# Rescheduling the early sample-key units: later one-hot turns, bias matmuls and row transposes, with new low-part placement on VectorE and GpSimd

A Trainium2 kernel in raw Bass, reviewed for correctness before it was run.

## The reference

~~~python
import math
import jax, jax.numpy as jnp
from jax import lax
import numpy as np
D_MODEL = 2048
BATCH = 1
SEQ = 256
DEPTH = 1
DEC_BATCH = 8
DEC_SEQ = 4
PAST_LEN = 2048
PAGE_SIZE = 128
N_HEADS = 8
HEAD_DIM = 128
ATTN_WIDTH = N_HEADS * HEAD_DIM
IDX_HEADS = 16
IDX_DIM = 64
TOPK_MAX = 256
CONV_WIDTH = D_MODEL // 2
CONV_K = 3
D_FF = 4 * D_MODEL
N_BUCKETS = 32
MAX_DISTANCE = 128
Q_BLOCK = 64
EPS = 1e-6
SPLITS = (ATTN_WIDTH, ATTN_WIDTH, ATTN_WIDTH,
          IDX_HEADS * IDX_DIM, IDX_DIM, IDX_HEADS,
          CONV_WIDTH, CONV_WIDTH, CONV_WIDTH,
          D_MODEL, D_MODEL)
N_IN = sum(SPLITS)
kernel_name = "hybrid_dsa_shortconv_gated_step"
def rmsnorm(x, g):
    xf = x.astype(jnp.float32)
    y = xf * lax.rsqrt(jnp.mean(xf * xf, axis=-1, keepdims=True) + EPS)
    return (y * g.astype(jnp.float32)).astype(x.dtype)
def rel_bucket(n):
    n = jnp.maximum(n, 0)
    max_exact = N_BUCKETS // 2
    nf = jnp.maximum(n, max_exact).astype(jnp.float32)
    large = max_exact + (jnp.log(nf / max_exact) / math.log(MAX_DISTANCE / max_exact)
                         * (N_BUCKETS - max_exact)).astype(jnp.int32)
    large = jnp.minimum(large, N_BUCKETS - 1)
    return jnp.where(n < max_exact, n, large)
def split_proj(h, w_in):
    B, T = h.shape[:2]
    p = h @ w_in
    pieces, off = [], 0
    for w in SPLITS:
        pieces.append(p[..., off:off + w])
        off += w
    q, k, v, qi, ki, wi, cx, cb, cc, ga, gb = pieces
    q = q.reshape(B, T, N_HEADS, HEAD_DIM)
    k = k.reshape(B, T, N_HEADS, HEAD_DIM)
    v = v.reshape(B, T, N_HEADS, HEAD_DIM)
    qi = qi.reshape(B, T, IDX_HEADS, IDX_DIM)
    return q, k, v, qi, ki, wi, cx, cb, cc, ga, gb
def indexer_topk(qi, wi, ki, q_pos, topk):
    s = jnp.einsum('bthd,bsd->bths', qi.astype(jnp.float32), ki.astype(jnp.float32)) * (IDX_DIM ** -0.5)
    score = jnp.einsum('bths,bth->bts', jax.nn.relu(s), wi.astype(jnp.float32) * (IDX_HEADS ** -0.5))
    key_pos = jnp.arange(ki.shape[1])
    adm = key_pos[None, None, :] <= q_pos[None, :, None]
    score = jnp.where(adm, score, -jnp.inf)
    _, idx = lax.top_k(score, topk)
    valid = idx <= q_pos[None, :, None]
    return idx, valid
def sparse_attend(q, k_sel, v_sel, idx, valid, q_pos, rel_bias):
    logits = jnp.einsum('bthd,btkhd->bthk', q.astype(jnp.float32), k_sel.astype(jnp.float32)) * (HEAD_DIM ** -0.5)
    bias = rel_bias.astype(jnp.float32)[rel_bucket(q_pos[None, :, None] - idx)]
    logits = logits + jnp.moveaxis(bias, -1, 2)
    logits = jnp.where(valid[:, :, None, :], logits, -jnp.inf)
    p = jax.nn.softmax(logits, axis=-1)
    out = jnp.einsum('bthk,btkhd->bthd', p, v_sel.astype(jnp.float32))
    return out.astype(q.dtype)
def prompt_attention(q, k, v, qi, ki, wi, rel_bias):
    B, T = q.shape[:2]
    topk = min(TOPK_MAX, T // 4)
    nb = T // Q_BLOCK
    bidx = jnp.arange(B)[:, None, None]
    def block(args):
        qb, qib, wib, pos = args
        idx, valid = indexer_topk(qib, wib, ki, pos, topk)
        ks = k[bidx, idx]
        vs = v[bidx, idx]
        return sparse_attend(qb, ks, vs, idx, valid, pos, rel_bias)
    def to_blocks(a):
        return jnp.moveaxis(a.reshape((B, nb, Q_BLOCK) + a.shape[2:]), 1, 0)
    pos = jnp.arange(T).reshape(nb, Q_BLOCK)
    out = lax.map(block, (to_blocks(q), to_blocks(qi), to_blocks(wi), pos))
    return jnp.moveaxis(out, 0, 1).reshape(B, T, N_HEADS, HEAD_DIM)
def sample_attention(q, k_new, v_new, qi, ki_new, wi, cache_k, cache_v, cache_kidx, page_table, rel_bias):
    DB, T = q.shape[:2]
    n_pages = page_table.shape[1]
    ps = cache_k.shape[1]
    past = n_pages * ps
    topk = min(TOPK_MAX, (past + T) // 4)
    ki_past = cache_kidx[page_table].reshape(DB, past, IDX_DIM)
    ki_all = jnp.concatenate([ki_past.astype(ki_new.dtype), ki_new], axis=1)
    q_pos = past + jnp.arange(T)
    idx, valid = indexer_topk(qi, wi, ki_all, q_pos, topk)
    bidx = jnp.arange(DB)[:, None, None]
    in_past = (idx < past)[..., None, None]
    pidx = jnp.minimum(idx, past - 1)
    phys = page_table[bidx, pidx // ps]
    off = pidx % ps
    nidx = jnp.clip(idx - past, 0, T - 1)
    ks = jnp.where(in_past, cache_k[phys, off].astype(k_new.dtype), k_new[bidx, nidx])
    vs = jnp.where(in_past, cache_v[phys, off].astype(v_new.dtype), v_new[bidx, nidx])
    return sparse_attend(q, ks, vs, idx, valid, q_pos, rel_bias)
def causal_conv(u, prev, conv_w):
    T = u.shape[1]
    full = jnp.concatenate([prev.astype(u.dtype), u], axis=1)
    y = sum(conv_w[j] * full[:, j:j + T] for j in range(CONV_K))
    return y, full[:, -(CONV_K - 1):]
def mix_out(attn, conv_y, cb, ga, gb, w_pa, w_pb, w_o):
    B, T = attn.shape[:2]
    a = attn.reshape(B, T, ATTN_WIDTH) @ w_pa
    c = (cb * conv_y) @ w_pb
    m = jax.nn.sigmoid(ga) * a + jax.nn.sigmoid(gb) * c
    return m @ w_o
def mlp(h, w1, w2):
    return jnp.square(jax.nn.relu(h @ w1)) @ w2
def setup_inputs(seed: int = 0) -> dict:
    key = jax.random.key(seed)
    ks = jax.random.split(key, 20)
    n_pages = PAST_LEN // PAGE_SIZE
    n_pool = (DEC_BATCH * n_pages * 5) // 4
    nrm = lambda k, shape, scale: jax.random.normal(k, shape, jnp.float32) * scale
    page_table = jax.random.permutation(ks[0], n_pool)[:DEC_BATCH * n_pages].reshape(DEC_BATCH, n_pages).astype(jnp.int32)
    return {
        "x_prompt": nrm(ks[1], (BATCH, SEQ, D_MODEL), 1.0),
        "x_sample": nrm(ks[2], (DEC_BATCH, DEC_SEQ, D_MODEL), 1.0),
        "cache_k": nrm(ks[3], (DEPTH, n_pool, PAGE_SIZE, N_HEADS, HEAD_DIM), 1.0),
        "cache_v": nrm(ks[4], (DEPTH, n_pool, PAGE_SIZE, N_HEADS, HEAD_DIM), 1.0),
        "cache_kidx": nrm(ks[5], (DEPTH, n_pool, PAGE_SIZE, IDX_DIM), 1.0),
        "state_conv": nrm(ks[6], (DEPTH, DEC_BATCH, CONV_K - 1, CONV_WIDTH), 1.0),
        "page_table": page_table,
        "rel_bias": nrm(ks[7], (N_BUCKETS, N_HEADS), 0.1),
        "norm_mix_g": 1.0 + nrm(ks[8], (DEPTH, D_MODEL), 0.01),
        "w_in": nrm(ks[9], (DEPTH, D_MODEL, N_IN), D_MODEL ** -0.5),
        "conv_w": nrm(ks[10], (DEPTH, CONV_K, CONV_WIDTH), CONV_K ** -0.5),
        "w_pa": nrm(ks[11], (DEPTH, ATTN_WIDTH, D_MODEL), ATTN_WIDTH ** -0.5),
        "w_pb": nrm(ks[12], (DEPTH, CONV_WIDTH, D_MODEL), CONV_WIDTH ** -0.5),
        "w_o": nrm(ks[13], (DEPTH, D_MODEL, D_MODEL), D_MODEL ** -0.5),
        "norm_mlp_g": 1.0 + nrm(ks[14], (DEPTH, D_MODEL), 0.01),
        "w_mlp_in": nrm(ks[15], (DEPTH, D_MODEL, D_FF), D_MODEL ** -0.5),
        "w_mlp_out": nrm(ks[16], (DEPTH, D_FF, D_MODEL), D_FF ** -0.5),
        "norm_final_g": 1.0 + nrm(ks[17], (D_MODEL,), 0.01),
    }
def reference(x_prompt, x_sample, cache_k, cache_v, cache_kidx, state_conv, page_table, rel_bias,
              norm_mix_g, w_in, conv_w, w_pa, w_pb, w_o, norm_mlp_g, w_mlp_in, w_mlp_out, norm_final_g):
    xp, xs = x_prompt, x_sample
    kp_l, vp_l, kip_l, sp_l, ks_l, vs_l, kis_l, ss_l = [], [], [], [], [], [], [], []
    for l in range(DEPTH):
        hp = rmsnorm(xp, norm_mix_g[l])
        qp, kp, vp, qip, kip, wip, cxp, cbp, ccp, gap, gbp = split_proj(hp, w_in[l])
        ap = prompt_attention(qp, kp, vp, qip, kip, wip, rel_bias)
        up = ccp * cxp
        zero_prev = jnp.zeros((up.shape[0], CONV_K - 1, CONV_WIDTH), up.dtype)
        yconv_p, sp = causal_conv(up, zero_prev, conv_w[l])
        xp = xp + mix_out(ap, yconv_p, cbp, gap, gbp, w_pa[l], w_pb[l], w_o[l])
        xp = xp + mlp(rmsnorm(xp, norm_mlp_g[l]), w_mlp_in[l], w_mlp_out[l])
        hs = rmsnorm(xs, norm_mix_g[l])
        qs, kn, vn, qis, kin, wis, cxs, cbs, ccs, gas, gbs = split_proj(hs, w_in[l])
        a_s = sample_attention(qs, kn, vn, qis, kin, wis, cache_k[l], cache_v[l], cache_kidx[l], page_table, rel_bias)
        us = ccs * cxs
        yconv_s, ss = causal_conv(us, state_conv[l], conv_w[l])
        xs = xs + mix_out(a_s, yconv_s, cbs, gas, gbs, w_pa[l], w_pb[l], w_o[l])
        xs = xs + mlp(rmsnorm(xs, norm_mlp_g[l]), w_mlp_in[l], w_mlp_out[l])
        kp_l.append(kp); vp_l.append(vp); kip_l.append(kip); sp_l.append(sp)
        ks_l.append(kn); vs_l.append(vn); kis_l.append(kin); ss_l.append(ss)
    y_prompt = rmsnorm(xp, norm_final_g)
    y_sample = rmsnorm(xs, norm_final_g)
    k_prompt = jnp.stack(kp_l)
    v_prompt = jnp.stack(vp_l)
    kidx_prompt = jnp.stack(kip_l)
    conv_prompt = jnp.stack(sp_l)
    k_sample = jnp.stack(ks_l)
    v_sample = jnp.stack(vs_l)
    kidx_sample = jnp.stack(kis_l)
    conv_sample = jnp.stack(ss_l)
    return (y_prompt, y_sample, k_prompt, v_prompt, kidx_prompt, conv_prompt,
            k_sample, v_sample, kidx_sample, conv_sample)
_drawn_inputs = setup_inputs
def setup_inputs(seed=0):
    import zlib
    import numpy as np
    out = dict(_drawn_inputs(seed))
    spreads = {}
    factors = {'rel_bias': 42.596,
     'norm_mix_g': 3.937,
     'norm_mlp_g': 37.381,
     'norm_final_g': 31.854,
     'cache_k': 4.249,
     'cache_v': 4.803,
     'cache_kidx': 4.708}
    for name, (base, spread) in spreads.items():
        noise = np.random.default_rng([zlib.crc32(name.encode()), seed]).standard_normal(out[name].shape)
        drawn = base * np.exp(spread * noise) if base else spread * noise
        out[name] = __import__('jax').numpy.asarray(drawn.astype(out[name].dtype))
    for name, factor in factors.items():
        out[name] = (out[name] * factor).astype(out[name].dtype)
    return out
~~~

## The kernel before

This version passed the check below.

Parts that the change does not touch are left out, as marked.

~~~python
from contextlib import ExitStack
import concourse.bass as bass
from concourse import mybir
ALU = mybir.AluOpType
ACT = mybir.ActivationFunctionType
F32 = mybir.dt.float32
I32 = mybir.dt.int32
F32R = mybir.dt.float32r
U32 = mybir.dt.uint32
AX_X = mybir.AxisListType.X
P = 128
D = 2048
KT = D // P
SEQ = 256
DB, DT = 8, 4
NS = DB * DT
TOK = SEQ + NS
H, HD = 8, 128
AW = H * HD
IH, ID = 16, 64
CW = 1024
CT = CW // P
DFF = 4 * D
PAST, PS = 2048, 128
NPG = PAST // PS
POOL = DB * NPG * 5 // 4
TOPK = 256
TOPP = 64
NB = 32
UNITS = TOPK // 4
NEG = -3.0e38
MARK = -3.3e38
CUT = -3.2e38
OFF = -1.0e30
EPS = 1e-6
QKS = float(HD) ** -0.5
BUCKET_LO = list(range(17)) + [19, 21, 24, 27, 31, 35, 40, 46, 52, 59, 67, 77, 87, 99, 113]
CK = 8
CN = 256
RING = 4
TW = 384
RK = 5
# ... lines 43 to 47 left out
NIN = GB0 + D
KW = ID + IH
SEGS = [QI0, Q0, K0, V0, CX0, CC0, CB0]
CONST_P = [("ident", P), ("rs", 4 * P), ("rall", P), ("s32", NS), ("b4", P), ("ok4", 4),
           ("iota", NPG), ("tpos", 1), ("nd", DT), ("lo", NB), ("npos", DT), ("par", 1), ("sel", 4)]
CONST_E = [("onehot", TW), ("amask", DB * P), ("causal", 3 * P), ("pgsel", P), ("r8", 1)]
KP, VP = 15, 31
AP0 = VP + 1
NEWKEY = 35
SHARED = range(5, 60, 2)
TOPS_AT = (6, 9, 12, 15, 18, 21)
RAW = 3
PICK = 1
Y_PIECES = ((0, 512), (512, 1024), (1024, D))
XT_PIECES = ((0, 2), (2, 4), (4, 8), (8, 12), (12, 16))
def unit_end(n):
    return 8 * KP + (3 + 19 * n // 5) // 2
def dve_low(u):
    p, j = divmod(u, 8)
    return p < 2 or u == 8 * KP + 4 or KP < p < VP and j in (2, 6) or VP <= p < VP + 8 and j % 2 == 1
def dve_lows(end):
    return sum(dve_low(u) for u in range(end))
def offsets(layout):
    at, out = 0, {}
    for name, n in layout:
        out[name] = (at, n)
        at += n
    return out, at
CP, CPW = offsets(CONST_P)
CE, CEW = offsets(CONST_E)
class Chain:
    def __init__(self, eng, sem):
# ... lines 80 to 91 left out
def build(nc, I, O):
    with ExitStack() as ctx:
        place = {}
        top = [-(-nc.sbuf_base // 64) * 64]
        def sb(name, shape, dt=F32, at=None):
# ... lines 97 to 101 left out
            place[name] = at
            return nc.alloc_sbuf_tensor_at(name, shape, dt, offset=at)
        def view(t, a, shape, parts=P):
            n = 1
# ... lines 106 to 108 left out
            if len(shape) == 1:
                return v
            names = "abcd"[:len(shape)]
            return v.rearrange(f"p ({' '.join(names)}) -> p {' '.join(names)}", **dict(zip(names, shape)))
        wring = sb("wring", [P, RING, CK, CN])
        xT = sb("xT", [P, KT, TOK])
        hA = sb("hA", [P, KT, TOK])
        zB = sb("zB", [P, KT, TOK])
        G = sb("G", [P, 2 * KT * TOK])
        qT = sb("qT", [P, H, TOK])
        kT = sb("kT", [P, H, TOK])
        uv = sb("uv", [P, CT * (SEQ + 2) + CT * DB * 6])
        kv = sb("kv", [P, RK, AW])
        knrep = sb("knrep", [P, AW])
        vnrep = sb("vnrep", [P, AW])
        scw = sb("scw", [P, PAST + 4])
        lg = sb("lg", [P, UNITS + 1, H])
# ... lines 126 to 159 left out
        XH, XL = sb("XH", [P, KT, TOK], F32R, at=place["qT"]), sb("XL", [P, KT, TOK], F32R, at=place["uv"])
        YH, YL = sb("YH", [P, KT, TOK], F32R, at=place["hA"]), sb("YL", [P, KT, TOK], F32R, at=place["G"] + 4 * KT * TOK)
        WH = sb("WH", [P, 2, CK, CN], F32R, at=place["wring"] + 2 * 4 * CK * CN)
        WL = sb("WL", [P, 2, CK, CN], F32R, at=place["uv"] + 4 * KT * TOK)
        raw = [wring[:, i // 2, CK // 2 * (i % 2):CK // 2 * (i % 2) + CK // 2, :] for i in range(4)]
        VH = sb("VH", [P, 4, 2, CN], F32R, at=place["wring"] + 2 * 4 * CK * CN)
        VL = sb("VL", [P, 4, 2, CN], F32R, at=place["wring"] + 3 * 4 * CK * CN)
# ... lines 167 to 190 left out
        GA, GB = view(G, 0, [KT, TOK]), view(G, KT * TOK, [KT, TOK])
# ... lines 192 to 221 left out
        smx, smt = lps[0][0:H, 0:P], lps[0][0:H, P:P + NS]
        def const(name, rows=P):
            where, t = (CP, cp) if name in CP else (CE, ce)
            a, n = where[name]
            return t[0:rows, a:a + n]
        PM = ctx.enter_context(nc.psum_tensor("PM", [P, 8, 512], F32))
        S = {n: ctx.enter_context(nc.semaphore(n)) for n in (
# ... lines 229 to 243 left out
        ld = [ctx.enter_context(nc.semaphore(f"weights_in{i}")) for i in range(RING)]
        ks = [ctx.enter_context(nc.semaphore(f"rows_in{i}")) for i in range(RK)]
        pages_in = [ctx.enter_context(nc.semaphore(f"pages_in{i}")) for i in range(DB)]
        xt_in = [ctx.enter_context(nc.semaphore(f"xt_in{i}")) for i in range(len(XT_PIECES))]
        scratch = nc.dram_tensor("bias_scratch", [H, P * (TW + 1)], F32, kind="Internal").ap()
        NPAIR = 4 * len(SEGS) + 16
        UNIT = 8
        C_MIX = UNIT * NPAIR
        C_WO = C_MIX + 16
        C_MLP = C_WO + 16
# ... lines 254 to 264 left out
        def evac_done(eng, n):
            eng.wait_ge(S["win_evac"], n - min(max(n - 20, 0), 4))
            if n > 20:
                eng.wait_ge(S["cc_evac"], min(n - 20, 4))
        block = ctx.enter_context(nc.Block())
        @block.sync
# ... lines 271 to 337 left out
        def _(pe):
            def bank(i, a=0, n=512, rows=P, r0=0):
                return PM[r0:r0 + rows, i, a:a + n]
            def transpose(out, in_):
                n = in_.shape[0]
                return pe.transpose(out, in_, cp[0:n, 0:n])
            def win_half(p, half, after=None):
                if half == 0 and p >= 2:
                    evac_done(pe, p - 1)
                for j in range(4):
# ... lines 348 to 362 left out
                    if after is not None:
                        after(j)
            def pairs(first, end):
                for p in range(first, end):
                    win_half(p, 0)
# ... lines 368 to 379 left out
            def wide(base, rhs, done, n0, before, m0, norm=None, relu=None, last=False):
                def turn(t, first, sums=False):
                    for i in range(4):
                        if sums and i == 1:
# ... lines 384 to 553 left out
            def samples(j):
                if j == 0:
# ... lines 556 to 559 left out
                    pe.wait_ge(S["pscore_relu"], IH)
                elif j == 1:
                    ask(0)
                    for i in range(DB):
                        m = pe.matmul(bank(3, 256 + DT * i, DT, ID), qs2[0:ID, i].rearrange("p h t -> p (h t)"),
                                      kiT[0:ID, SEQ + DT * i:SEQ + DT * i + DT], start=True, stop=True)
                    m.then_inc(S["snew_done"], 1)
                elif j == 2:
                    for b in range(1, DB):
                        ask(b)
# ... lines 570 to 580 left out
            prompt_scores(12)
            win_half(4, 0, samples)
            win_half(4, 1)
            bias_table()
            pe.wait_ge(S["scomb_added"], 9)
            pairs(5, 8)
            win_half(8, 0)
            pe.wait_ge(S["win_evac"], 8)
            pe.wait_ge(S["ptw_read"], 1)
            for quad in range(2):
                for i in range(4):
                    m = transpose(bank(4 + quad, i * P, P, NS), qT[:, 4 * quad + i, SEQ:TOK])
                m.then_inc(S["qn_turned"], 1)
            win_half(8, 1)
            pe.wait_ge(S["qn_copied"], 2)
            pe.wait_ge(S["tab_copied"], 1)
            for half in range(2):
                pe.matmul(bank(6 + half), const("rall", NS), qn[:, 512 * half:512 * half + 512],
                          start=True, stop=True).then_inc(S["q_wide"], 1)
            pairs(9, KP - 1)
            def picked(j):
                if j == 0:
                    pe.wait_ge(S["comb_ready"], 1)
                    pe.matmul(bank(4, 0, TOPK), const("rall", NS), comb[:, 0:UNITS, :].rearrange("p u s -> p (u s)"),
                              start=True, stop=True).then_inc(S["spread_done"], 1)
            win_half(KP - 1, 0, picked if PICK == 0 else None)
            win_half(KP - 1, 1, picked if PICK == 1 else None)
            def oneb_turn(g):
                pe.wait_ge(S["oneb_ready"], g + 1)
                if g >= 2:
                    pe.wait_ge(S["oneb_copied"], g - 1)
                for i in range(4):
                    m = transpose(bank(4 + g % 2, i * P, P), scw[:, (4 * g + i) * P:(4 * g + i) * P + P])
                m.then_inc(S["oneb_turned"], 1)
            win_half(KP, 0)
            win_half(KP, 1)
            oneb_turn(0)
            win_half(KP + 1, 0)
            oneb_turn(1)
            oneb_turn(2)
            win_half(KP + 1, 1)
            oneb_turn(3)
            def bias_at(j):
                if j == 0:
                    pe.wait_ge(S["oneb_copied"], 4)
                    pe.wait_ge(S["rbk_ready"], 5)
                    pe.matmul(bank(4, 0, 4), const("rall", NS), comb[:, UNITS, :],
                              start=True, stop=True).then_inc(S["spread_done"], 1)
                for g in range(*((0, 3), (3, 8), (8, 13), (13, 16))[j]):
                    m = pe.matmul(bank(5, 4 * H * g, 4 * H), onebT[:, g * P:g * P + P], rbk[:], start=True, stop=True)
                if j == 3:
                    m.then_inc(S["bias_done"], 1)
            win_half(KP + 2, 0, bias_at)
            def turn_rows(n):
                out = bank(5 - n % 2)
                if n == 0:
                    pe.wait_ge(S["bias_copied"], 1)
                elif n == 1:
                    pe.wait_ge(S["newpos_read"], 1)
                else:
                    pe.wait_ge(S["nat_copied"], n - 1)
                if n < 8:
                    src, q, quad = kT if n < 4 else vT, n % 4 // 2, n % 2
                    pe.wait_ge(S["win_evac"], 12 if n < 4 else 16)
                    for i in range(4):
                        m = transpose(bank(5 - n % 2, i * P, P), src[:, 4 * quad + i, q * P:q * P + P])
                elif n < 12:
                    src, quad = kT if n < 10 else vT, n % 2
                    for i in range(4):
                        m = transpose(bank(5 - n % 2, i * P, P, NS), src[:, 4 * quad + i, SEQ:TOK])
                else:
                    pe.wait_ge(S["state_in"], 16)
                    for i in range(CT):
                        m = transpose(bank(5 - n % 2, 2 * DB * i, 2 * DB), stN[:, i * P:i * P + P])
                m.then_inc(S["nat_done"], 1)
            def rows_at(p, half):
                def after(j):
                    n = 4 * (p - KP - 2) + 2 * (half - 1) + j // 2
                    if j % 2 and n < 13:
                        turn_rows(n)
                return after
            win_half(KP + 2, 1, rows_at(KP + 2, 1))
            for p in range(KP + 3, KP + 6):
                for half in range(2):
                    win_half(p, half, rows_at(p, half))
            pairs(KP + 6, 26)
            win_half(26, 0)
            pe.wait_ge(S["ul_ready"], 1)
            pe.wait_ge(S["nat_copied"], 13)
            for half in range(2):
                for i in range(4):
                    m = transpose(bank(4 + half, i * P, P, 18), ulast[:, 4 * half + i, :])
                m.then_inc(S["ul_turned"], 1)
            win_half(26, 1)
            pairs(27, VP - 1)
            def prompt_logits(h):
                if h:
                    pe.wait_ge(S["plog_read"], h)
# ... lines 679 to 698 left out
            def sums(j):
                if j == 0:
                    pe.wait_ge(S["soft_ready"], 2)
                    transpose(bank(7, 0, H), smx).then_inc(S["soft_turned"], 1)
                elif j == 3:
                    pe.wait_ge(S["soft_ready"], 3)
                    pe.matmul(bank(5, 0, H), const("b4"), small[:, 16:16 + H], start=True, stop=True).then_inc(S["soft_turned"], 1)
            win_half(VP - 1, 0, tops)
            win_half(VP - 1, 1, sums)
            def unit_sum(ring, rows, first=False):
                for h in range(H):
                    q, c = NS * (h % 4), h // 4 * HD
                    m = pe.matmul(PM[q:q + NS, 6, c:c + HD], sp[:, ring, h, :], rows[:, h * HD:h * HD + HD],
                                  start=(first and h < 4), stop=False, skip_group_check=True)
                m.then_inc(S["unit_summed"], 1)
            def v_unit(v):
                n = UNITS + v
                pe.wait_ge(S["sp_ready"], v + 2)
                pe.wait_ge(ks[n % RK], 16 * (n // RK + 1))
                unit_sum((1 + v) % 2, kv[:, n % RK, :])
            def values_at(p, half):
                def after(j):
                    v = UNIT * (p - VP) + 4 * half + j
                    if v == 0:
                        pe.wait_ge(S["sp_ready"], 1)
                        pe.wait_ge(S["vn_in"], 16 * DT)
                        unit_sum(0, vnrep[:], True)
                    if j % 2 and v < UNITS:
                        v_unit(v - 1)
                        v_unit(v)
                return after
            for p in range(VP, AP0 + H + 1):
                h = p - AP0
                if 0 <= h < H:
# ... lines 733 to 763 left out
        def _(act):
            def bank(i, a=0, n=512, rows=P, r0=0):
                return PM[r0:r0 + rows, i, a:a + n]
            def copy(out, in_, **kw):
# ... lines 768 to 789 left out
            shared_at = {unit_end(n) + 4: n for n in SHARED}
            def highs(end):
                for u in range(split[0], min(end, C_MIX)):
                    act.wait_ge(ld[u // 2 % 4], 16 * (u // 8 + 1))
# ... lines 794 to 878 left out
            for at in range(2 * DB):
                b, c = at // 2, at % 2
                if at in (2, 4, 6):
                    highs(UNIT * 4 + 4 + at // 2)
                act.wait_ge(S["sscore_done"], at + 1)
                if b >= 2:
# ... lines 885 to 897 left out
            act.wait_ge(S["early_free"], 1)
            highs(UNIT * 8 + 8)
            for quad in range(2):
                act.wait_ge(S["qn_turned"], quad + 1)
                copy(qn[:, 512 * quad:512 * quad + 512], bank(4 + quad, rows=NS)).then_inc(S["qn_copied"], 1)
            for p in range(8, 12):
                evac(p, kT[:, 2 * (p - 8):2 * (p - 8) + 2, :])
# ... lines 905 to 907 left out
            act.wait_ge(S["pscore_acc"], IH)
            def oneb_copy(g):
                act.wait_ge(S["oneb_turned"], g + 1)
                copy(onebT[:, 512 * g:512 * g + 512], bank(4 + g % 2)).then_inc(S["oneb_copied"], 1)
            def rows_copy(n):
                act.wait_ge(S["nat_done"], n + 1)
                if n < 8:
                    out, in_ = (Kn if n < 4 else Vp)[:, n % 4 // 2, 512 * (n % 2):512 * (n % 2) + 512], bank(5 - n % 2)
                elif n < 12:
                    out, in_ = (kn if n < 10 else vn)[:, 512 * (n % 2):512 * (n % 2) + 512], bank(5 - n % 2, rows=NS)
                else:
                    out = us[:, :, :, 0:2]
                    in_ = bank(5 - n % 2, 0, 2 * CT * DB).rearrange("p (i b j) -> p i b j", i=CT, b=DB)
                copy(out, in_).then_inc(S["nat_copied"], 1)
                if n in (3, 7, 9, 11):
                    act.wait_ge(S["nat_copied"], n + 1)
                if n == 3:
                    act.dma_start(O["k_prompt"].rearrange("(q p) d -> p q d", p=P), Kn).then_inc(S["k_vn_out"], 16)
                elif n == 7:
                    act.dma_start(O["v_prompt"].rearrange("(q p) d -> p q d", p=P), Vp).then_inc(S["kept_out"], 16)
                elif n == 9:
                    act.dma_start(O["k_sample"], kn).then_inc(S["kn_out"], 16)
                elif n == 11:
                    act.dma_start(O["v_sample"], vn).then_inc(S["k_vn_out"], 16)
            for p in range(12, 28):
                if p == KP:
                    highs(UNIT * p + 12)
                    oneb_copy(0)
                elif p == KP + 1:
                    highs(UNIT * p + 8)
                    oneb_copy(1)
                    oneb_copy(2)
                    highs(UNIT * p + 12)
                    oneb_copy(3)
                elif p == KP + 2:
                    highs(UNIT * p + 8)
                    act.wait_ge(S["bias_done"], 1)
                    copy(lgb.rearrange("p u h -> p (u h)"), bank(5)).then_inc(S["bias_copied"], 1)
                    act.dma_start(stN, I["state_conv"]).then_inc(S["state_in"], 16)
                for c in range(UNIT):
                    n = 4 * (p - KP - 2) + (c - 4) // 2
                    if c % 2 and 0 <= n < 13:
                        highs(UNIT * p + c + 5)
                        rows_copy(n)
                if p == 24:
                    act.wait_ge(S["k_vn_out"], 32)
                elif p == 26:
                    highs(UNIT * p + 8)
                    for half in range(2):
                        act.wait_ge(S["ul_turned"], half + 1)
                        copy(uN[:, 512 * half:512 * half + 512], bank(4 + half, rows=18)).then_inc(S["ul_copied"], 1)
                    act.wait_ge(S["ul_copied"], 2)
                    act.dma_start(O["conv_prompt"], uN[0:2, :]).then_inc(S["u_out"], 16)
                    act.dma_start(O["conv_sample"], uN[2:18, :]).then_inc(S["u_out"], 16)
                i = 2 * (p % 4)
                if 20 <= p < 24:
                    highs(UNIT * p + 12)
                elif p < 16:
                    evac(p, vT[:, i:i + 2, :])
                else:
                    evac(p, zB[:, CT + i:CT + i + 2, :] if p < 20 else cbT[:, i:i + 2, :])
                if p in (KP + 5, KP + 6):
                    name, rows = ("k_sample", knrep) if p == KP + 5 else ("v_sample", vnrep)
                    if p == KP + 5:
                        act.wait_ge(S["kn_out"], 16)
                    else:
                        act.wait_ge(S["k_vn_out"], 32)
                    for t in range(DT):
                        act.dma_start(rows[t:P:DT, :], O[name].rearrange("(b t) w -> t b w", t=DT)[t].unsqueeze(1).to_broadcast([DB, DT, AW])
                                      ).then_inc(S["kn_in" if p == KP + 5 else "vn_in"], 16)
            def prompt_turned(h):
                act.wait_ge(S["pt_turned"], h + 1)
                if h:
                    act.wait_ge(S["po_done"], h)
                copy(pT[:], bank(5, 0, 3 * P)).then_inc(S["pt_copied"], 1)
            def prompt_copied(h):
                act.wait_ge(S["po_done"], h + 1)
                copy(zB[:, h, 0:SEQ], bank(7, 0, SEQ)).then_inc(S["po_copied"], 1)
            def prompt_exp(h):
                act.wait_ge(S["pmax_ready"], h + 1)
                for i, (a, b) in enumerate(((0, P), (P, 3 * P))):
                    act.activation(lps[h % 2][:, a:b], lps[h % 2][:, a:b], ACT.Exp, bias=qstep[:, i:i + 1],
                                   accum_out=qstep[:, 2 + i:3 + i]).then_inc(S["pexp_done"], 1)
            def gate(p):
                g = GA if p < 36 else GB
                evac(p, g[:, 2 * (p % 36 % 28):2 * (p % 36 % 28) + 2, :], ACT.Sigmoid)
            for p in range(28, VP - 1):
                gate(p)
            highs(UNIT * (VP - 1) + 9)
            act.wait_ge(S["lg_shifted"], 1)
            act.activation(lg[:], lg[:], ACT.Exp).then_inc(S["lg_exp"], 1)
            gate(VP - 1)
            act.wait_ge(S["u_out"], 32)
            for p in range(VP, AP0 + H + 1):
                h = p - AP0
                if p == VP + UNITS // UNIT:
                    highs(UNIT * p + 5)
                    act.wait_ge(S["unit_summed"], UNITS + 1)
                    copy(osb, bank(6, 0, 2 * P)).then_inc(S["o_copied"], 1)
                if 0 <= h < H:
                    highs(UNIT * p + 6)
                    prompt_exp(h)
                if 0 < h <= H:
                    highs(UNIT * p + 8)
                    prompt_turned(h - 1)
                if 32 <= p < 36:
                    highs(UNIT * p + 12)
                    act.wait_ge(S["conv_done"], p - 31)
                elif p >= 39:
                    highs(UNIT * p + 12)
                    act.wait_ge(S["po_done"], H if p == AP0 + H else 2)
                gate(p)
                if 0 < h <= H:
                    prompt_copied(h - 1)
                if p == VP + UNITS // UNIT:
                    act.wait_ge(S["ot_done"], 1)
                    copy(zB[:, 0:H, SEQ:TOK], bank(6, 0, H * NS).rearrange("p (h n) -> p h n", h=H)).then_inc(S["ot_copied"], 1)
# ... lines 1025 to 1029 left out
            for p in range(AP0 + H + 2, NPAIR - 1):
                gate(p)
            highs(C_MIX)
            def high(c):
                n = c - C_MIX
# ... lines 1035 to 1037 left out
            def squares(w):
# ... lines 1039 to 1041 left out
                b = 4 + 2 * (w % 2)
                for n, (at, a, rows) in enumerate(((b, 0, P), (b, 2 * P, P), (b + 1, 0, NS))):
                    m = act.activation(sqy[0:rows, 3 * (w % 2) + n, :], bank(at, a, 2 * P, rows), ACT.Square, accum_out=ssy[0:rows, n, w:w + 1])
                m.then_inc(S["y_squared"], 1)
# ... lines 1046 to 1100 left out
        def _(dve):
            step = Chain(dve, S["dve_step"])
            def bank(i, a=0, n=512, rows=P, r0=0):
                return PM[r0:r0 + rows, i, a:a + n]
            dve.memset(ones[:], 1.0).then_inc(S["consts_set"], 1)
# ... lines 1106 to 1108 left out
            done = [0]
            def lows(end):
                for u in range(done[0], end):
                    if dve_low(u):
# ... lines 1113 to 1266 left out
            for i in range(TOPK // 8):
                v8 = vals[:, 8 * i:8 * i + 8]
                step(dve.max(v8, sc2))
                step(dve.max_index(ix[:, 8 * i:8 * i + 8], v8, sc2))
                if i + 1 < TOPK // 8:
# ... lines 1272 to 1289 left out
            def prompt_top(i):
                for a, b in ((0, P), (P, 3 * P)):
                    step(dve.max(m8p[:], mask2[:, a:b]))
                    step(dve.match_replace(mask2[:, a:b], m8p[:], mask2[:, a:b], MARK))
            for i in range(2):
# ... lines 1295 to 1300 left out
            step(dve.tensor_reduce(pw, every, AX_X, ALU.add))
            dve.tensor_scalar(row, pw, float(PAST - 1), None, ALU.min)
            step(dve.tensor_scalar(pgi[:], pw, float(PAST - 1), None, ALU.min))
            step(dve.tensor_scalar(pgi[:], pgi[:], 7, None, ALU.logical_shift_right))
            step(dve.tensor_tensor(eq, pgi[:].unsqueeze(2).to_broadcast([P, UNITS, NPG]),
                                   const("iota").unsqueeze(1).to_broadcast([P, UNITS, NPG]), ALU.is_equal))
            step(dve.tensor_tensor(eqp, eq, ptw[:].unsqueeze(1).to_broadcast([P, UNITS, NPG]), ALU.mult))
            step(dve.tensor_reduce(dist[:], eqp, AX_X, ALU.add))
            step(dve.scalar_tensor_tensor(out=row, in0=dist[:], scalar=float(PS), in1=row, op0=ALU.mult, op1=ALU.add))
            dve.tensor_copy(offs[:], row).then_inc(S["rows_ready"], 1)
            lows(UNIT * KP + 5)
            step(dve.tensor_scalar(dist[:], pw, -1.0, const("tpos")[:, 0:1], ALU.mult, ALU.add))
            dve.wait_ge(S["rows_ready"], 1)
            step(dve.tensor_scalar(row, pw, PAST - 0.5, OFF, ALU.is_gt, ALU.mult))
            step(dve.tensor_tensor(eqn, pos.unsqueeze(1).to_broadcast([NS, DT, TOPK]),
                                   const("npos", NS).unsqueeze(2).to_broadcast([NS, DT, TOPK]), ALU.is_equal))
            step(dve.tensor_reduce(comb[:, UNITS, :], eqn, AX_X, ALU.max))
            def one_hot(g):
                u = slice(UNITS // 4 * g, UNITS // 4 * g + UNITS // 4)
                dve.tensor_tensor(oneb[:, u, :], dist[:, u].unsqueeze(2).to_broadcast([P, UNITS // 4, NB]),
                                  const("lo").unsqueeze(1).to_broadcast([P, UNITS // 4, NB]), ALU.is_ge).then_inc(S["oneb_ready"], 1)
            def by_query(rows):
                by2 = rows.rearrange("p (a b) -> p a b", a=2)
                step(dve.tensor_tensor(by2, by2, PM[:, 6:8, :], ALU.mult))
            def by_head(rows, out):
                dve.tensor_reduce(out, rows.rearrange("p (h d) -> p h d", h=H), AX_X, ALU.add).then_inc(S["unit_read"], 1)
            def half_unit(rows, out):
                for e in (1, 0):
                    part = rows[:, 512 * e:512 * e + 512]
                    m = dve.tensor_tensor(part, part, PM[:, 6 + e, :], ALU.mult)
                    if e:
                        m.then_inc(S["unit_made"], 1)
                    else:
                        step(m)
                dve.tensor_reduce(out, rows[:, 0:512].rearrange("p (h d) -> p h d", h=H // 2), AX_X, ALU.add).then_inc(S["unit_read"], 1)
            dve.wait_ge(S["q_wide"], 2)
            cx = zB[:, CT:KT, :]
            def gated(p):
# ... lines 1339 to 1342 left out
                    dve.wait_ge(S["win_evac"], 20)
                dve.tensor_tensor(up[:, i:i + 2, 2:SEQ + 2], PM[:, b:b + 2, 0:SEQ], cx[:, i:i + 2, 0:SEQ], ALU.mult)
                dve.tensor_tensor(us[:, i:i + 2, :, 2:6], PM[:, b:b + 2, SEQ:TOK].rearrange("p i (b t) -> p i b t", b=DB),
                                  cx[:, i:i + 2, SEQ:TOK].rearrange("p i (b t) -> p i b t", b=DB), ALU.mult).then_inc(S["cc_evac"], 1)
            turn = 20
            for n in range(UNITS):
                dve.wait_ge(ks[n % RK], 16 * (n // RK + 1))
                if n in SHARED:
                    half_unit(kv[:, n % RK, :], lg[:, n, 0:H // 2])
                else:
                    by_query(kv[:, n % RK, :])
                    by_head(kv[:, n % RK, :], lg[:, n, :])
                lows(unit_end(n) + 4)
                if 1 <= n < 5:
                    one_hot(n - 1)
                elif n == 10:
                    dve.wait_ge(S["spread_done"], 3)
                    step(dve.tensor_tensor(m8[:, 0:4], bank(4, 0, 4), const("sel"), ALU.mult))
                    step(dve.tensor_reduce(m8[:, 4:5], m8[:, 0:4], AX_X, ALU.add))
                    dve.tensor_scalar(newsel[:], m8[:, 4:5], -1.0, -OFF, ALU.add, ALU.mult).then_inc(S["newpos_read"], 1)
                    dve.wait_ge(S["newpos_read"], 1)
                    step(dve.tensor_scalar(rnew, rnew, newsel[:, 0:1], None, ALU.add))
                elif n == NEWKEY:
                    dve.wait_ge(S["kn_in"], 16 * DT)
                    by_query(knrep[:])
                    lows(unit_end(n) + 5)
                elif n == NEWKEY + 6:
                    by_head(knrep[:], qstep_k[:])
                    dve.wait_ge(S["unit_read"], n + 2)
                    lows(unit_end(n) + 5)
                    step(dve.scalar_tensor_tensor(out=rnew, in0=qstep_k[:], scalar=QKS, in1=rnew, op0=ALU.mult, op1=ALU.add))
                if n in TOPS_AT:
                    prompt_top(2 + TOPS_AT.index(n))
                if turn < 24 and unit_end(n) > UNIT * turn + UNIT:
                    gated(turn)
                    turn += 1
                    if turn == 24:
                        dve.wait_ge(S["cc_evac"], 4)
                        dve.wait_ge(S["nat_copied"], 13)
                        dve.tensor_copy(ulast[:, :, 0:2], up[:, :, SEQ:SEQ + 2])
                        dve.tensor_copy(ulast[:, :, 2:18].rearrange("p i (b j) -> p i b j", j=2), us[:, :, :, 4:6]).then_inc(S["ul_ready"], 1)
            past = lg[:, 0:UNITS, :]
            dve.wait_ge(S["unit_read"], UNITS + 1)
            dve.wait_ge(S["unit_act"], len(SHARED))
            dve.wait_ge(S["bias_copied"], 1)
            step(dve.scalar_tensor_tensor(out=past, in0=past, scalar=QKS, in1=lgb, op0=ALU.mult, op1=ALU.add))
            step(dve.tensor_tensor(past, past, row.unsqueeze(2).to_broadcast([P, UNITS, H]), ALU.add))
            byh = lg[:].rearrange("p u h -> p h u")
            dve.tensor_reduce(small[:, 0:H], byh, AX_X, ALU.max).then_inc(S["soft_ready"], 1)
            lows(UNIT * (VP - 1) + 4)
            dve.wait_ge(S["soft_turned"], 1)
            step(dve.tensor_reduce(smt, bank(4, 0, P, H).rearrange("p (n s) -> p n s", s=4), AX_X, ALU.max))
            dve.tensor_copy(smx.rearrange("p (n s) -> p n s", s=4), smt.unsqueeze(2).to_broadcast([H, NS, 4])).then_inc(S["soft_ready"], 1)
            dve.wait_ge(S["soft_turned"], 2)
            dve.tensor_tensor(lg[:], lg[:], bank(7, 0, H).unsqueeze(1).to_broadcast([P, UNITS + 1, H]), ALU.subtract).then_inc(S["lg_shifted"], 1)
            lows(UNIT * (VP - 1) + 9)
            dve.wait_ge(S["lg_exp"], 1)
            dve.tensor_reduce(small[:, 16:16 + H], byh, AX_X, ALU.add).then_inc(S["soft_ready"], 1)
# ... lines 1401 to 1409 left out
            def prompt_row(h):
# ... lines 1411 to 1417 left out
                step(dve.tensor_tensor(lp[:], lp[:], mask2[:], ALU.add))
                dve.tensor_reduce(qstep[:, 0:1], lp[:, 0:P], AX_X, ALU.max, negate=True)
                dve.tensor_reduce(qstep[:, 1:2], lp[:, P:3 * P], AX_X, ALU.max, negate=True).then_inc(S["pmax_ready"], 1)
            def prompt_scale(h):
                lp = lps[h % 2]
# ... lines 1423 to 1426 left out
            def tap(j, i):
                return gcol[:, 3 * KT + CT * j + i:3 * KT + CT * j + i + 1]
            def conv_samples():
                x = cx[:, :, SEQ:TOK].rearrange("p i (b t) -> p i b t", b=DB)
# ... lines 1431 to 1436 left out
            def conv_taps(i, js):
                if i == 0 and 0 in js:
                    dve.wait_ge(S["pads_zero"], 1)
                    evac_done(dve, 28)
# ... lines 1441 to 1541 left out
            for f in range(DFF // D):
                base = C_MLP + 32 * f
                def relu_pair(t, i, root=False):
# ... lines 1545 to 1548 left out
                    dve.scalar_tensor_tensor(out=tr[:, i], in0=PM[:, 2 * i:2 * i + 2, 0:TOK], scalar=0.0,
                                             in1=rinv[:].unsqueeze(1).to_broadcast([P, 2, TOK]),
                                             op0=ALU.max, op1=ALU.mult).then_inc(S["relu_raw"], 1)
                    dve.wait_ge(S["relu_raw"], t * 2 + (8 * f + i + 1))
                    step(dve.tensor_tensor(trq, tr[:, i], tr[:, i], ALU.mult))
# ... lines 1554 to 1604 left out
        def _(pool):
# ... lines 1606 to 1611 left out
            done = [0]
            def lows(n):
                for u in range(done[0], n):
                    if not dve_low(u):
                        pool.wait_ge(S["vh_ready"], u + 1)
                        r = raw[u // 2 % 4][:, 2 * (u % 2):2 * (u % 2) + 2, :]
                        pool.tensor_tensor(VL[:, u % 4], r, VH[:, u % 4], ALU.subtract).then_inc(S["vl_pool"], 1)
                done[0] = max(n, done[0])
            def gather(n):
                src, u = ("cache_k", n) if n < UNITS else ("cache_v", n - UNITS)
                if RK <= n < UNITS + RK:
                    pool.wait_ge(S["unit_read"], n - RK + 1 + (n - RK > NEWKEY + 6))
                    if n - RK in SHARED:
                        pool.wait_ge(S["unit_act"], SHARED.index(n - RK) + 1)
                elif n >= UNITS + RK:
                    pool.wait_ge(S["unit_summed"], u - RK + 2)
                pool.indirect_dma_start(out=kv[:, n % RK, :], out_offset=None, in_=I[src],
                                        in_offset=bass.IndirectOffsetOnAxis(ap=offs[:, u:u + 1], axis=0)).then_inc(ks[n % RK], 16)
            for b in range(DB):
                lows(2 * UNIT + 6 + (2 * b if b < 6 else b + 5))
                page(b)
            lows(UNIT * KP + 4)
            pool.wait_ge(S["rows_ready"], 1)
            pool.wait_ge(S["q_wide"], 2)
            for n in range(UNITS + RK):
                lows(UNIT * KP + 4 + n if n < RK + 3 else unit_end(n - RK) + 6)
                gather(n)
                if n == 28:
                    pool.wait_ge(S["nat_done"], 12)
                    pool.memset(up[:, :, 0:2], 0.0).then_inc(S["pads_zero"], 1)
            for v in range(0, UNITS - RK):
                lows(UNIT * VP + v + 5)
                gather(UNITS + RK + v)
            lows(C_MIX)
            def square_pairs(before, n0):
                for w in range(8):
                    pool.wait_ge(S["res_add"], before + w + 1)
                    x2 = xT[:, 2 * w:2 * w + 2, :]
# ... lines 1650 to 1706 left out
_SHAPES = {"x_prompt": (SEQ, D), "x_sample": (NS, D), "cache_k": (POOL * PS, AW), "cache_v": (POOL * PS, AW),
# ... lines 1708 to 1711 left out
_OUTS = [("y_prompt", (SEQ, D), (1, SEQ, D)), ("y_sample", (NS, D), (DB, DT, D)),
# ... lines 1713 to 1721 left out
def kernel(**inputs):
# ... lines 1723 to 1739 left out
    for name, a in arrays.items():
        I[name] = nc.dram_tensor(name, a.shape, mybir.dt.from_np(a.dtype), kind="ExternalInput").ap()
    O = {name: nc.dram_tensor("out_" + name, shape, F32, kind="ExternalOutput").ap() for name, shape, _ in _OUTS}
# ... lines 1743 to 1746 left out
~~~

## The change

The first gathered key rows arrive later than the old schedule assumed, so the work that depends on them is moved later in the projection stream. A new `key_place(n)` sets how many weight-split low parts VectorE finishes around key unit n. The one-hot transposes, the bias matmuls and the K/V row transposes move half a pair later on TensorE, with matching moves on ScalarE. VectorE takes two more low parts in pair KP, and GpSimd's early low parts are re-spaced so that projection matmuls need not wait on the key units.

~~~diff
--- before.py
+++ after.py
@@ -61,11 +61,13 @@
 Y_PIECES = ((0, 512), (512, 1024), (1024, D))
 XT_PIECES = ((0, 2), (2, 4), (4, 8), (8, 12), (12, 16))
 def unit_end(n):
     return 8 * KP + (3 + 19 * n // 5) // 2
+def key_place(n):
+    return max(unit_end(n), 8 * KP + 7 + 2 * min(n, 4) + 8 * max(n - 4, 0) // 5)
 def dve_low(u):
     p, j = divmod(u, 8)
-    return p < 2 or u == 8 * KP + 4 or KP < p < VP and j in (2, 6) or VP <= p < VP + 8 and j % 2 == 1
+    return p < 2 or u in (8 * KP + 4, 8 * KP + 6, 8 * KP + 7) or KP < p < VP and j in (2, 6) or VP <= p < VP + 8 and j % 2 == 1
 def dve_lows(end):
     return sum(dve_low(u) for u in range(end))
 def offsets(layout):
     at, out = 0, {}
@@ -613,14 +615,13 @@
                     m = transpose(bank(4 + g % 2, i * P, P), scw[:, (4 * g + i) * P:(4 * g + i) * P + P])
                 m.then_inc(S["oneb_turned"], 1)
             win_half(KP, 0)
             win_half(KP, 1)
+            win_half(KP + 1, 0)
             oneb_turn(0)
-            win_half(KP + 1, 0)
+            win_half(KP + 1, 1)
             oneb_turn(1)
             oneb_turn(2)
-            win_half(KP + 1, 1)
-            oneb_turn(3)
             def bias_at(j):
                 if j == 0:
                     pe.wait_ge(S["oneb_copied"], 4)
                     pe.wait_ge(S["rbk_ready"], 5)
@@ -629,9 +630,11 @@
                 for g in range(*((0, 3), (3, 8), (8, 13), (13, 16))[j]):
                     m = pe.matmul(bank(5, 4 * H * g, 4 * H), onebT[:, g * P:g * P + P], rbk[:], start=True, stop=True)
                 if j == 3:
                     m.then_inc(S["bias_done"], 1)
-            win_half(KP + 2, 0, bias_at)
+            win_half(KP + 2, 0)
+            oneb_turn(3)
+            win_half(KP + 2, 1, bias_at)
             def turn_rows(n):
                 out = bank(5 - n % 2)
                 if n == 0:
                     pe.wait_ge(S["bias_copied"], 1)
@@ -654,17 +657,16 @@
                         m = transpose(bank(5 - n % 2, 2 * DB * i, 2 * DB), stN[:, i * P:i * P + P])
                 m.then_inc(S["nat_done"], 1)
             def rows_at(p, half):
                 def after(j):
-                    n = 4 * (p - KP - 2) + 2 * (half - 1) + j // 2
+                    n = 4 * (p - KP - 3) + 2 * half + j // 2
                     if j % 2 and n < 13:
                         turn_rows(n)
                 return after
-            win_half(KP + 2, 1, rows_at(KP + 2, 1))
-            for p in range(KP + 3, KP + 6):
+            for p in range(KP + 3, KP + 7):
                 for half in range(2):
                     win_half(p, half, rows_at(p, half))
-            pairs(KP + 6, 26)
+            pairs(KP + 7, 26)
             win_half(26, 0)
             pe.wait_ge(S["ul_ready"], 1)
             pe.wait_ge(S["nat_copied"], 13)
             for half in range(2):
@@ -929,24 +931,23 @@
                     act.dma_start(O["k_sample"], kn).then_inc(S["kn_out"], 16)
                 elif n == 11:
                     act.dma_start(O["v_sample"], vn).then_inc(S["k_vn_out"], 16)
             for p in range(12, 28):
-                if p == KP:
+                if p == KP + 1:
+                    highs(UNIT * p + 8)
+                    oneb_copy(0)
                     highs(UNIT * p + 12)
-                    oneb_copy(0)
-                elif p == KP + 1:
-                    highs(UNIT * p + 8)
                     oneb_copy(1)
                     oneb_copy(2)
-                    highs(UNIT * p + 12)
-                    oneb_copy(3)
                 elif p == KP + 2:
                     highs(UNIT * p + 8)
+                    oneb_copy(3)
+                    highs(UNIT * p + 12)
                     act.wait_ge(S["bias_done"], 1)
                     copy(lgb.rearrange("p u h -> p (u h)"), bank(5)).then_inc(S["bias_copied"], 1)
                     act.dma_start(stN, I["state_conv"]).then_inc(S["state_in"], 16)
                 for c in range(UNIT):
-                    n = 4 * (p - KP - 2) + (c - 4) // 2
+                    n = 4 * (p - KP - 3) + c // 2
                     if c % 2 and 0 <= n < 13:
                         highs(UNIT * p + c + 5)
                         rows_copy(n)
                 if p == 24:
@@ -965,17 +966,17 @@
                 elif p < 16:
                     evac(p, vT[:, i:i + 2, :])
                 else:
                     evac(p, zB[:, CT + i:CT + i + 2, :] if p < 20 else cbT[:, i:i + 2, :])
-                if p in (KP + 5, KP + 6):
-                    name, rows = ("k_sample", knrep) if p == KP + 5 else ("v_sample", vnrep)
-                    if p == KP + 5:
+                if p in (KP + 6, KP + 7):
+                    name, rows = ("k_sample", knrep) if p == KP + 6 else ("v_sample", vnrep)
+                    if p == KP + 6:
                         act.wait_ge(S["kn_out"], 16)
                     else:
                         act.wait_ge(S["k_vn_out"], 32)
                     for t in range(DT):
                         act.dma_start(rows[t:P:DT, :], O[name].rearrange("(b t) w -> t b w", t=DT)[t].unsqueeze(1).to_broadcast([DB, DT, AW])
-                                      ).then_inc(S["kn_in" if p == KP + 5 else "vn_in"], 16)
+                                      ).then_inc(S["kn_in" if p == KP + 6 else "vn_in"], 16)
             def prompt_turned(h):
                 act.wait_ge(S["pt_turned"], h + 1)
                 if h:
                     act.wait_ge(S["po_done"], h)
@@ -1314,8 +1315,9 @@
             step(dve.tensor_scalar(row, pw, PAST - 0.5, OFF, ALU.is_gt, ALU.mult))
             step(dve.tensor_tensor(eqn, pos.unsqueeze(1).to_broadcast([NS, DT, TOPK]),
                                    const("npos", NS).unsqueeze(2).to_broadcast([NS, DT, TOPK]), ALU.is_equal))
             step(dve.tensor_reduce(comb[:, UNITS, :], eqn, AX_X, ALU.max))
+            lows(UNIT * KP + 8)
             def one_hot(g):
                 u = slice(UNITS // 4 * g, UNITS // 4 * g + UNITS // 4)
                 dve.tensor_tensor(oneb[:, u, :], dist[:, u].unsqueeze(2).to_broadcast([P, UNITS // 4, NB]),
                                   const("lo").unsqueeze(1).to_broadcast([P, UNITS // 4, NB]), ALU.is_ge).then_inc(S["oneb_ready"], 1)
@@ -1351,12 +1353,12 @@
                     half_unit(kv[:, n % RK, :], lg[:, n, 0:H // 2])
                 else:
                     by_query(kv[:, n % RK, :])
                     by_head(kv[:, n % RK, :], lg[:, n, :])
-                lows(unit_end(n) + 4)
+                lows(key_place(n) + 4)
                 if 1 <= n < 5:
                     one_hot(n - 1)
-                elif n == 10:
+                elif n == 8:
                     dve.wait_ge(S["spread_done"], 3)
                     step(dve.tensor_tensor(m8[:, 0:4], bank(4, 0, 4), const("sel"), ALU.mult))
                     step(dve.tensor_reduce(m8[:, 4:5], m8[:, 0:4], AX_X, ALU.add))
                     dve.tensor_scalar(newsel[:], m8[:, 4:5], -1.0, -OFF, ALU.add, ALU.mult).then_inc(S["newpos_read"], 1)
@@ -1372,9 +1374,9 @@
                     lows(unit_end(n) + 5)
                     step(dve.scalar_tensor_tensor(out=rnew, in0=qstep_k[:], scalar=QKS, in1=rnew, op0=ALU.mult, op1=ALU.add))
                 if n in TOPS_AT:
                     prompt_top(2 + TOPS_AT.index(n))
-                if turn < 24 and unit_end(n) > UNIT * turn + UNIT:
+                if turn < 24 and key_place(n) > UNIT * turn + UNIT:
                     gated(turn)
                     turn += 1
                     if turn == 24:
                         dve.wait_ge(S["cc_evac"], 4)
@@ -1633,9 +1635,9 @@
             lows(UNIT * KP + 4)
             pool.wait_ge(S["rows_ready"], 1)
             pool.wait_ge(S["q_wide"], 2)
             for n in range(UNITS + RK):
-                lows(UNIT * KP + 4 + n if n < RK + 3 else unit_end(n - RK) + 6)
+                lows(UNIT * KP + 4 if n == 0 else UNIT * KP + 5 + n if n < 3 else UNIT * KP + 6 + n if n < RK + 2 else unit_end(n - RK) + 6)
                 gather(n)
                 if n == 28:
                     pool.wait_ge(S["nat_done"], 12)
                     pool.memset(up[:, :, 0:2], 0.0).then_inc(S["pads_zero"], 1)
~~~

## The check

The check is the build for the chip, then a run in the instruction-level simulator with its race detector on. The run must end, and the outputs must be finite and agree with the reference within bounds. The ways it can end:

A. it passes
B. a data race: two accesses to the same memory (SBUF, PSUM or DRAM) that nothing orders, a PSUM bank conflict among them
C. a semaphore race: a wait that different increments can meet, or an increment or clear that is not ordered with a wait and can change what the wait sees
D. deadlock or hang: instructions wait on each other for ever, whether the build finds the cycle, the simulator stops, or the run times out
E. NaN or inf turns up in an output or on the way
F. wrong values: finite, but they differ from the reference by more than the check allows
G. a read of memory that was never written or still holds another tile's data, or an access out of bounds
H. the build refuses the kernel: no space, an operand or instruction that the hardware rules do not allow, or a check of the builder such as low-precision accumulation
I. the chip stops the program with an error

## The review, before the run

The new positions are worked out with KP = 15 and UNIT = 8. VH and VL hold four units, so `highs(x+4)` is legal once TensorE has finished x units.

**TensorE against ScalarE, the moved pieces.**
- `oneb_turn(0)` sits at x=132 and ScalarE calls `highs(136)` first.
- Turns 1 and 2 sit at x=136, after `highs(140)`. Turn 3 sits at x=140, after `highs(144)`.
- `bias_done` comes at x=144, after `highs(148)`.
- `turn_rows(n)` follows unit 144+2n+1, and `highs(8p+c+5)` matches it.

All are consistent with the ring depth.

**Banks 4 and 5.** Turn 2 waits for `oneb_copied` 1 and turn 3 for 2. `bias_at` waits for 4. `turn_rows(0)` waits for `bias_copied`, and `turn_rows(1)` for `newpos_read`. These are safe.

**Counts.** There are still 13 row turns and 13 copies. The `k_sample` and `v_sample` readbacks move to pairs 21 and 22, after copies 9 and 11 in pair 20, and they keep their DMA waits. `gated(20)` still falls at n=25. GpSimd's `nat_done` 12 is reached at x=168, which its `lows(171)` allows.

**Low parts.** Each u belongs to one engine through `dve_low`. Units 124, 126 and 127 go to VectorE, and 126 and 127 are covered by the added `lows(UNIT * KP + 8)`. GpSimd does 125 before gather 1. No gap here.

**Least trusted: ScalarE's half of the shared units.** `shared_at = {unit_end(n) + 4: n for n in SHARED}` is untouched. It sits beside `highs`, so ScalarE evidently does its half of key unit n when the high-part loop reaches that u. It must wait there for `unit_made`, which `half_unit` raises on VectorE. The old code was safe because VectorE, before unit n, did only `lows(unit_end(n-1)+4)`, which never passes `unit_end(n)+4`. Now VectorE runs `lows(key_place(n) + 4)`, and `key_place` is ahead of `unit_end` over the early units.

First cycle, unit 5:
- `unit_end(5)` is 131, so ScalarE stops at u=135 for unit 5.
- `key_place(4) = max(129, 120+7+8) = 135`, so VectorE's trip 4 runs `lows(139)`.
- Unit 138 is pair 17, j=2, so `dve_low` is true and VectorE waits for `vh_ready` 139.
- ScalarE cannot make highs 136 to 138 until it passes u=135, and that needs `unit_made` from VectorE's trip 5.

VectorE waits for ScalarE and ScalarE for VectorE. It makes no difference whether the shared step stands before or after high 135. In the old code trip 4 ran `lows(133)`, which ends with unit 130.

Second cycle, independent of the first:
- The `spread_done` 3 wait moved from n=10 to n=8.
- That increment comes from `bias_at(0)`, which waits for `oneb_copied` 4.
- ScalarE now does `oneb_copy(3)` after `highs(144)`, which includes u = `unit_end(9)+4` = 142, the shared step of unit 9.
- VectorE reaches unit 9 only after trip 8, which is waiting for `spread_done`.

In the old order `oneb_copy(3)` followed `highs(140)`, and the wait stood after unit 9.

No other engine can break either cycle. `vh_ready` is raised only by ScalarE's high parts, and `unit_made` only by `half_unit`. Engine queues run in order. TensorE then starves for high parts, and GpSimd stalls on `vh_ready`.

**Numerics, shapes and indices.** The arithmetic, operands and tile shapes are unchanged, so wrong values would need an ordering fault first. The extra waits only delay writers and readers, and no access loses its wait.

**Remaining doubt.** The body of `highs` is not shown. If its shared step did not block, the rest of the schedule closes.

Chances: A 9%, B 2%, C 1%, D 85%, E 0.5%, F 1%, G 0.5%, H 0.5%, I 0.5%.

Forecast: D.

## The result

The version deadlocked.

~~~text
DeadlockException: Deadlock detected!
simulate(): machine quiescent with 34 timeline(s) still parked — deadlock:
  core 0 I-12359: parked on DeviceAcquire { device: Engine { engine: Activation, component: WAIT_STAGE }, role: OTHER, parts: DeviceParts { mask: 65535, mode: 0 } }
  core 0 I-12359: parked on SemWait { wait: SyncWait { sync_type: semaphore, id: 189, ant_name: Some("unit_made"), wait_mode: sem_ge_imm, wait_value: Some(1), wait_reg: None }, receive_overhead_ns: 8 }
  core 0 I-12360: parked on DeviceAcquire { device: Engine { engine: Activation, component: WAIT_STAGE }, role: OTHER, parts: DeviceParts { mask: 65535, mode: 0 } }
  core 0 I-12361: parked on DeviceAcquire { device: Engine { engine: Activation, component: WAIT_STAGE }, role: OTHER, parts: DeviceParts { mask: 65535, mode: 0 } }
  core 0 I-12362: parked on DeviceAcquire { device: Engine { engine: Activation, component: WAIT_STAGE }, role: OTHER, parts: DeviceParts { mask: 65535, mode: 0 } }
  core 0 I-12364: parked on DeviceAcquire { device: Engine { engine: Activation, component: WAIT_STAGE }, role: OTHER, parts: DeviceParts { mask: 65535, mode: 0 } }
  core 0 I-12366: parked on DeviceAcquire { device: Engine { engine: Activation, component: WAIT_STAGE }, role: OTHER, parts: DeviceParts { mask: 65535, mode: 0 } }
  core 0 I-14612: parked on SemWait { wait: SyncWait { sync_type: semaphore, id: 233, ant_name: Some("vh_ready"), wait_mode: sem_ge_imm, wait_value: Some(139), wait_reg: None }, receive_overhead_ns: 7 }
  core 0 I-14613: parked on DeviceAcquire { device: Engine { engine: DVE, component: WAIT_STAGE }, role: OTHER, parts: DeviceParts { mask: 65535, mode: 0 } }
  core 0 I-14615: parked on DeviceAcquire { device: Engine { engine: DVE, component: WAIT_STAGE }, role: OTHER, parts: DeviceParts { mask: 65535, mode: 0 } }
  core 0 I-14616: parked on DeviceAcquire { device: Engine { engine: DVE, component: WAIT_STAGE }, role: OTHER, parts: DeviceParts { mask: 65535, mode: 0 } }
  core 0 I-14618: parked on DeviceAcquire { device: Engine { engine: DVE, component: WAIT_STAGE }, role: OTHER, parts: DeviceParts { mask: 65535, mode: 0 } }
  core 0 I-14620: parked on DeviceAcquire { device: Engine { engine: DVE, component: WAIT_STAGE }, role: OTHER, parts: DeviceParts { mask: 65535, mode: 0 } }
  core 0 I-14622: parked on DeviceAcquire { device: Engine { engine: DVE, component: WAIT_STAGE }, role: OTHER, parts: DeviceParts { mask: 65535, mode: 0 } }
  core 0 I-14623: parked on DeviceAcquire { device: Engine { engine: DVE, component: WAIT_STAGE }, role: OTHER, parts: DeviceParts { mask: 65535, mode: 0 } }
[cut]
~~~

## The repair

A later version passed the same check. Against the failing version:

~~~diff
--- before.py
+++ after.py
@@ -783,19 +783,19 @@
             act.wait_ge(S["consts_set"], 3)
             act.activation(small[:, 12:13], eps[:, 0:1], ACT.Sqrt)
             split = [0]
             def unit_heads(n):
                 act.wait_ge(S["unit_made"], SHARED.index(n) + 1)
                 for h in range(H // 2, H):
                     row = kv[:, n % RK, h * HD:h * HD + HD]
                     m = act.activation(row, row, ACT.Copy, accum_out=lg[:, n, h:h + 1])
                 m.then_inc(S["unit_act"], 1)
-            shared_at = {unit_end(n) + 4: n for n in SHARED}
+            shared_at = {key_place(n) + 4: n for n in SHARED}
             def highs(end):
                 for u in range(split[0], min(end, C_MIX)):
                     act.wait_ge(ld[u // 2 % 4], 16 * (u // 8 + 1))
                     if u >= 4:
                         act.wait_ge(S["chunk_used"], u - 3)
                     copy(VH[:, u % 4], raw[u // 2 % 4][:, 2 * (u % 2):2 * (u % 2) + 2, :]).then_inc(S["vh_ready"], 1)
                     if u in shared_at:
                         unit_heads(shared_at[u])
                 split[0] = max(split[0], min(end, C_MIX))
~~~

## Why

The deadlock is between ScalarE and VectorE, over the shared key units. The change moved the `lows` call that follows the unit's sums in each VectorE trip from `unit_end` to `key_place` and left ScalarE's shared-unit stops on `unit_end`.

**ScalarE, in code order.** The repair's context prints the body of `highs`. For each u it waits on `ld` and, from u = 4, on `chunk_used`, copies VH and raises `vh_ready`. If u is in `shared_at`, it then calls `unit_heads`, which begins with `act.wait_ge(S["unit_made"], SHARED.index(n) + 1)`. The failing version still has `shared_at = {unit_end(n) + 4: n for n in SHARED}`. With KP = 15, `unit_end(5)` = 120 + (3 + 19)//2 = 131, so unit 5's wait stands right after high part 135. At that point `vh_ready` can reach at most 136. Unit 5 is the first entry of `SHARED = range(5, 60, 2)`, so the wait is for `unit_made` >= 1.

**VectorE, in code order.** Trip 4 of the key loop handles unit 4 and then runs `lows(key_place(n) + 4)`. `half_unit`, which raises `unit_made`, is first called in trip 5. `key_place(4)` = max(129, 120 + 7 + 8) = 135, so trip 4 runs `lows(139)`. Its last VectorE unit is 138 (pair 17, j = 2), which needs `vh_ready` >= 139.

So ScalarE waits after high 135 for an increment that VectorE makes in trip 5. VectorE waits in trip 4 for highs 136 to 138, which ScalarE issues only after that wait. The tool prints exactly these two values: Activation on `unit_made` with `wait_value: Some(1)`, and VectorE on `vh_ready` with `wait_value: Some(139)`. The parked `WAIT_STAGE` entries are instructions held up on the same two engines.

Before the change, trip 4 ran `lows(133)`. Its last VectorE unit was 130, which needs only `vh_ready` 131.

**The repair.** One line matters: `shared_at = {key_place(n) + 4: n for n in SHARED}`. `key_place(5)` = max(131, 120 + 7 + 8 + 1) = 136, so unit 5's wait moves behind high 140. Trip 4 needs only high 138, so VectorE reaches trip 5.

The cure is general for this pair of lines. Before trip n, VectorE needs highs below `key_place(n - 1) + 4`. ScalarE stops for unit n only after high `key_place(n) + 4`, and `key_place` never decreases. The ordering is restored and no wait was removed. The rest of the diff hunk is context.

**A second cycle in the failing code, not run.** `spread_done` 3 is now awaited in trip 8, and it depends on `oneb_copy(3)`, which follows `highs(144)`. Unit 9's old stop, `unit_end(9) + 4` = 142, lies inside that call and needs `half_unit` in trip 9. The first cycle stopped the run before this one could form. The repair removes it as well: `key_place(9)` = 143 puts that stop at 147, after `oneb_copy(3)`. Unit 7's stop moves to 143, and trip 7 comes before trip 8's wait.

**Unrelated lines.** The moved turns and bias matmuls, the row-copy index, the readback pairs, the new units in `dve_low` and the GpSimd spacing stand unchanged in the version that passed.

**Not settled.** The message is cut, so the waits of TensorE and GpSimd are not shown. Restoring `unit_end` in VectorE's `lows` was not run; by the code, that alone would leave the second cycle.

## On a chip

A chip would hang too: two in-order engines each wait on a semaphore that only the other's later instruction raises. The Trainium skill's page on debugging hangs lists an unsatisfiable set of semaphore waits as a cause of kernel hangs, and its PSUM page states that the ScalarE and VectorE queues are strict FIFO. No chip run is shown.

## The review in hindsight

The review was right. It named both semaphores that the tool printed, and the value 139 for `vh_ready`; it gave no value for `unit_made`. The deciding step was to look for users of `unit_end` that the diff had not touched. It found `shared_at`, then compared ScalarE's stop at u = 135 with VectorE's `lows(139)` one trip before `half_unit`. It also checked that the order of the shared step and high 135 did not matter, which closed part of the gap left by the unseen body of `highs`. That the shared step blocks was inferred and kept as a stated doubt; the repair's context shows that it does.

There is one small slip about a bystander: "TensorE then starves for high parts". In the printed order, `oneb_turn(2)` comes before unit 136 and waits for `oneb_copied` 1. ScalarE's `oneb_copy(0)` stands behind `highs(136)`, which contains the blocked step at 135. By the code, TensorE would stop there first. This changes nothing in the cycle, and the cut message does not show TensorE.

The second cycle it names holds up in the arithmetic, but the run stopped at the first.

## What to carry to other kernels

When a change replaces a schedule formula on one engine, search for every other use of the old formula, including tables built once that a helper consults. For a handshake in both directions between in-order engines, take each trip and compare the highest count one engine demands before it signals with the count the other has raised when it stops to wait for that signal. Start with the trips where the old and new formulas differ most, which here were the early ones.
